# A change to a kernel

A Trainium2 kernel in raw Bass. Each change is traced through the code before it is run; then its result is given, and at the end why.

## The inputs

From the reference program:

~~~python
D_MODEL = 1024
BATCH = 1
SEQ = 256
DEPTH = 2
N_META = 16
N_HEADS = 16
N_KV_HEADS = 4
HEAD_DIM = 64
GROUP = N_HEADS // N_KV_HEADS
WINDOW = 128
BLOCK = 128
ATTN_SCALE = 1.0 / math.sqrt(HEAD_DIM)
Q_DIM = N_HEADS * HEAD_DIM
KV_DIM = N_KV_HEADS * HEAD_DIM
QKV_DIM = Q_DIM + 2 * KV_DIM
NEG_INF = -1e30
NUM_BUCKETS = 32
MAX_EXACT = NUM_BUCKETS // 2
MAX_DISTANCE = 128
RWKV_HEAD = 64
RWKV_HEADS = D_MODEL // RWKV_HEAD
D_DECAY_LORA = 64
D_AAA_LORA = 64
D_GATE_LORA = 160
GN_EPS = 64e-5
D_FF = int(round(8 * D_MODEL / 3 / 256)) * 256
N_EXPERTS = 8
TOP_K = 2
D_FF_EXPERT = 7 * D_MODEL // 2
ALPHA = (2 * DEPTH) ** 0.25
BETA = (8 * DEPTH) ** -0.25
LN_EPS = 1e-5
N_ATTN = (DEPTH + 1) // 2
N_RWKV = DEPTH // 2
kernel_name = "hybrid_swa_sink_rwkv7_moe_deepnorm"
~~~

The reference program's inputs, by name, type and shape:

~~~text
x: float32 [1, 256, 1024]
meta_tokens: float32 [16, 1024]
rel_bias: float32 [32, 16]
ln_mix_g: float32 [2, 1024]
ln_mix_b: float32 [2, 1024]
ln_ffn_g: float32 [2, 1024]
ln_ffn_b: float32 [2, 1024]
attn_w_qkv: float32 [1, 1024, 1536]
attn_b_qkv: float32 [1, 1536]
attn_sinks: float32 [1, 16]
attn_w_o: float32 [1, 1024, 1024]
rwkv_mu: float32 [1, 6, 1024]
rwkv_w0: float32 [1, 1024]
rwkv_w1: float32 [1, 1024, 64]
rwkv_w2: float32 [1, 64, 1024]
rwkv_a0: float32 [1, 1024]
rwkv_a1: float32 [1, 1024, 64]
rwkv_a2: float32 [1, 64, 1024]
rwkv_g1: float32 [1, 1024, 160]
rwkv_g2: float32 [1, 160, 1024]
rwkv_k_k: float32 [1, 1024]
rwkv_k_a: float32 [1, 1024]
rwkv_r_k: float32 [1, 16, 64]
rwkv_w_rkv: float32 [1, 3, 1024, 1024]
rwkv_lnx_g: float32 [1, 1024]
rwkv_lnx_b: float32 [1, 1024]
rwkv_w_o: float32 [1, 1024, 1024]
ffn_w_gu: float32 [1, 1024, 5632]
ffn_w_down: float32 [1, 2816, 1024]
moe_router: float32 [1, 1024, 8]
moe_w_gu: float32 [1, 8, 1024, 7168]
moe_w_down: float32 [1, 8, 3584, 1024]
~~~

## The kernel

This version passes the check below. Parts that the changes do not touch are left out, as marked.

~~~python
from contextlib import ExitStack
import numpy as np
import concourse.bass as bass
from concourse import mybir
from concourse.alu_op_type import AluOpType as ALU
F32, I32 = mybir.dt.float32, mybir.dt.int32
F32R = mybir.dt.float32r
ACT = mybir.ActivationFunctionType
AX = mybir.AxisListType
P = 128
D = 1024
KC = D // P
N_META, SEQ = 16, 256
T = N_META + SEQ
HEADS, KV_HEADS, HD = 16, 4, 64
# ... lines 16 to 37 left out
CH = 64
N_CH = -(-T // CH)
LEVELS = [2, 4, 8, 16, 32]
VECS = ["g0", "b0", "g1", "b1", "g2", "b2", "g3", "b3", "mu_r", "mu_k", "mu_v", "mu_w", "mu_a", "mu_g",
        "w0", "a0", "k_k", "k_a", "r_k", "lnx_g", "lnx_b", "b_q"]
VCOL = {n: KC * i for i, n in enumerate(VECS)}
VCOL["b_k"] = KC * len(VECS)
N_VEC = KC * len(VECS) + 2
def recurrence_order():
    def halves(names, c, i=0):
        return [(x, c, i, g) for x in names for g in range(2)]
    parts = {}
    for c in range(N_CH):
        more = ["bk"] if c < N_CH - 1 else []
        parts["first", c] = (halves(["b_ra", "k_ra", "l_v"] + more, c),
                             halves(["b_ra", "k_ra", "ttm0", "ttm", "tm0", "tm", "vnat"] + more, c))
        for i in range(len(levels_of(c))):
            parts["level", c, i] = (halves(["u"], c, i) + [(x, c, i, g) for g in range(2) for x in ("tu", "tut")],
# ... lines 56 to 67 stand in the diff
        while state or ahead:
            if state:
                order.append(state.pop(0))
            if ahead:
                order.append(ahead.pop(0))
    pe = [x for part in order for x in parts[part][0]]
    dve = [x for part in order for x in parts[part][1]]
    return order, {x: n + 1 for n, x in enumerate(pe)}, {x: n + 1 for n, x in enumerate(dve)}
def tokens_of(c):
# ... lines 77 to 87 stand in the diff
SL_GROUP = 4
CAP = 96
TOKENS = T - N_META
TT = TOKENS // P
PASSES = -(-TOKENS // CAP)
HALF = EXPERTS // 2 * CAP
JOBS = 2 * KC
# ... lines 95 to 102 left out
MASKS = ["low2", "low2T", "upper_eq", "upper"] + [f"off{b}" for b in LEVELS] + ["eye64"]
def build(nc, A, OUT):
    ctx = ExitStack()
    with ctx:
        def sb(name, shape, dtype=F32):
            return ctx.enter_context(nc.sbuf_tensor(name, shape, dtype))
        def sem(name):
            return ctx.enter_context(nc.semaphore(name))
# ... lines 111 to 115 left out
        rstd = sb("rstd", [P, T])
        eye = sb("eye", [P, P])
        ones_d = sb("ones_d", [P, P])
        same_head = sb("same_head", [P, P])
        mean_head = sb("mean_head", [P, P])
        vec = sb("vec", [P, N_VEC])
        wc = sb("wc", [P, KC, N_CH])
        flag = ctx.enter_context(nc.sbuf_tensor("flag", [P, 1], I32))
        with nc.sbuf_tensor("arena", [P, ARENA], F32) as arena, nc.sbuf_tensor("spare", [P, SPARE], F32) as spare:
# ... lines 125 to 130 left out
        PS = ctx.enter_context(nc.psum_tensor("PS", [P, 8, 512], F32))
        scratch = nc.dram_tensor("bias_lines", (HEADS, 2 * LINE), F32, kind="Internal").ap()
# ... lines 133 to 145 left out
        def v_of(name, m):
            return vec[:, VCOL[name] + m:VCOL[name] + m + 1]
        def v_all(name, n=T):
            return vec[:, VCOL[name]:VCOL[name] + KC].unsqueeze(2).broadcast_to([P, KC, n])
# ... lines 150 to 179 left out
        r_ = carve(0, KC, T)
        k_ = carve(2176, KC, T)
        v_ = carve(4352, KC, T)
        kk = carve(6528, KC, T)
# ... lines 184 to 186 left out
        OV = 15232
        mix_w, mix_a, mix_g = carve(0, KC, T), carve(2176, KC, T), carve(4352, KC, T)
        lora1 = carve(12928, KC, 288)
        g2 = carve(17408, 2, D)
        w2a2 = carve(19584, D)
        hidden = carve(6528, 3, T)
# ... lines 193 to 196 left out
        omk = carve(1856, KC, memory=spare)
        restart = carve(1856 + KC, 2, T, memory=spare)
        out_hi = rounded("out_hi", 2176, [P, KC, T])
        out_lo = rounded("out_lo", 4352, [P, KC, T])
        e1 = carve(OV + T * KC, KC, T)
        em = cum
# ... lines 203 to 236 left out
        before = next_of(EXPERTS, EXPERTS)
# ... lines 238 to 252 left out
        hi_free, slab_used = sem("rounded_weights_used"), sem("slab_multiplied")
# ... lines 254 to 256 left out
        mix_hi_set, mix_split = sem("mix_rounded"), sem("mix_split")
# ... lines 258 to 281 left out
        zsum = [sem(f"residual{i}_added") for i in range(4)]
        ln_pe = [sem(f"ln{i}_sums") for i in range(4)]
        ln_dve = [sem(f"ln{i}_vector_steps") for i in range(4)]
        ln_act = [sem(f"ln{i}_scalar_steps") for i in range(4)]
        mixed, xx_steps = sem("mixed"), sem("shift_steps")
        rkv_kept = sem("rkv_kept")
# ... lines 288 to 293 stand in the diff
        gn_dve, gn_act, gn_pe = sem("gn_vector_steps"), sem("gn_scalar_steps"), sem("gn_sums")
        rt_pe, rt_dve, rt_act = sem("router_products"), sem("router_vector_steps"), sem("router_scalar_steps")
        picked = sem("picks_built")
        yn_rounded, yn_split = sem("expert_out_rounded"), sem("expert_out_split")
        slots_ps, slots_kept = sem("slot_gates_in_psum"), sem("slot_gates_kept")
        put_ps, put_kept = sem("puts_in_psum"), sem("puts_kept")
# ... lines 300 to 332 left out
        def _(pool):
            pool.dma_start(bv[0:1, :], A["b_v"]).then_inc(s_bv, 16)
            pool.dma_start(sinks[:, :], A["sinks"].broadcast_to([P, HEADS])).then_inc(s_sinks, 16)
# ... lines 336 to 338 left out
            pool.dma_start(same_head[:, :], A["squares"][:, 2 * P:3 * P]).then_inc(s_const, 16)
# ... lines 340 to 345 left out
            pool.dma_start(scratch, line[0:HEADS, :])\
                .then_inc(s_line_out, 16)
            pool.wait_ge(s_line_out, 16)
            for t, (q0, qn, kn) in enumerate(Q_TILES):
                for s, k0, k1 in ((0, 0, N_META), (1, N_META, kn)):
                    src = bass.AP(tensor=scratch.tensor, offset=s * LINE + T - q0 - qn + k0,
                                  ap=[[1, qn], [2 * LINE, HEADS], [1, k1 - k0]])
                    pool.dma_start(bias_of(t)[0:qn, :, k0:k1], src).then_inc(s_bias[t], 16)
            pool.wait_ge(slab_used, SL_DN + 2)
# ... lines 355 to 360 stand in the diff
            pool.dma_start(places, A["places"][:, 0:PASSES * CAP + P]).then_inc(s_router, 16)
            pool.dma_start(ones[:, :], A["places"][:, PASSES * CAP + P:]).then_inc(s_router, 16)
        @block.tensor
        def _(pe):
            def products(n, b, width, pieces, tokens_stay=False, before=None):
                def mm(out, w, x, start, stop):
# ... lines 367 to 369 left out
                for i, (c, hi, lo, out, start, stop) in enumerate(pieces):
# ... lines 371 to 374 left out
                    last = mm(out, w, lo, False, False)
                last.then_inc(hi_free, 1)
                pe.wait_ge(slab_taken, n + 1)
                for c, hi, lo, out, start, stop in pieces:
                    last = mm(out, w_lo[:, b, width * c:width * (c + 1)], hi, False, stop)
                last.then_inc(slab_used, 1)
            def linear(base, outs, chunks, x_hi, x_lo, ready, kept=None, before_out=0):
                for n in range(base, base + outs * chunks // TILES):
# ... lines 383 to 389 left out
                    products(n, n % 2, P, [(t, x_hi(k), x_lo(k), PS[:, m, 0:T], k == 0, k == chunks - 1)
                                           for t, (m, k) in enumerate(tiles)], before=before)
# ... lines 392 to 407 left out
            for i in range(3):
                n = min(512, 2 * LINE - 512 * i)
                pe.matmul(PS[0:HEADS, i, 0:n], rbias[0:33, :], onehot[0:33, 512 * i:512 * i + n],
# ... lines 411 to 443 left out
            def parts(u):
                kn = Q_TILES[units[u][0]][2]
                return [(i, min(P, kn - P * i)) for i in range(-(-kn // P))]
            def probs_times_values(u):
# ... lines 448 to 452 left out
                for p in range(2):
                    g = 2 * (m // 4) + p
                    for i, n in parts(u):
                        mm = pe.matmul(PS[64 * p:64 * p + 64, 6 + u % 2, 0:qn], vn[0:n, i, 64 * g:64 * g + 64],
                                       prT[0:n, u % 2, p, i, 0:qn], start=i == 0, stop=i == len(parts(u)) - 1)
# ... lines 458 to 460 left out
            for u, (t, m) in enumerate(units):
# ... lines 462 to 467 left out
                for p in range(2):
                    for i, n in parts(u):
# ... lines 470 to 492 left out
            for k in range(KC):
                pe.wait_ge(mixed, k + 1)
# ... lines 495 to 498 left out
            for k in range(KC):
                pe.wait_ge(mixed, 8 + 2 * (k + 1))
                for p, x in ((0, mix_w), (1, mix_a)):
                    mm = pe.matmul(PS[64 * p:64 * p + 64, 4, 0:T], lora1[:, k, 64 * p:64 * p + 64], x[:, k, :],
                                   start=k == 0, stop=k == KC - 1)
            mm.then_inc(l1_ps, 1)
            def bank_free(i):
                if i >= 8:
                    x = ITEMS[i - 8][0] == "g"
# ... lines 508 to 523 stand in the diff
                        pe.matmul(PS[:, (i + p) % 8, 0:T], w2a2[64 * p:64 * p + 64, at],
                                  hidden[64 * p:64 * p + 64, 0, :], start=True, stop=True).then_inc(l2_ps, 1)
            def head_rows_of_k():
                pe.wait_ge(pre_act, PRE_A["square"])
                pe.wait_ge(rkv_kept, 16)
                for m in range(KC):
                    mm = pe.matmul(PS[0:HEADS, 7, 0:T], to_head[:, m, :], z[:, m, :], start=m == 0, stop=m == KC - 1)
                mm.then_inc(pre_pe, 1)
            def norms_of_k():
                pe.wait_ge(pre_dve, PRE["root"])
                pe.wait_ge(r_kept, 2)
                for m in range(6):
                    pe.matmul(PS[:, (4 + m) % 8, 0:T], from_head[:, m, :], rstd[0:HEADS, :], start=True, stop=True)
                for m in range(6, KC):
                    for i in range(2):
                        mm = pe.matmul(PS[:, 4 + 2 * (m - 6) + i, T:T + T // 2], from_head[:, m, :],
                                       rstd[0:HEADS, T // 2 * i:T // 2 * (i + 1)], start=True, stop=True)
                mm.then_inc(pre_pe, 1)
            for i in range(3):
                for n in range(SL_RKV + 4 * i, SL_RKV + 4 * (i + 1)):
                    base = SL_RKV + 4 * i
                    def before(t):
                        m, k = divmod((n - base) * TILES + t, KC)
                        if k == 0:
                            if i == 0:
                                bank_free(len(ITEMS) + m)
                            elif i == 1:
                                pe.wait_ge(rkv_kept, m + 1)
                            elif m < 4:
                                pe.wait_ge(rkv_kept, 8 + m + 1)
                            elif m < 6:
                                pe.wait_ge(r_kept, m - 1)
                            else:
                                pe.wait_ge(pre_dve, PRE["kk1"])
# ... lines 558 to 567 left out
            def head_sums(square, x, wait, value, done):
                pe.wait_ge(wait, value)
                for m in range(KC):
                    mm = pe.matmul(PS[:, m, 0:T], square, x(m), start=True, stop=True)
# ... lines 572 to 582 left out
            def per_head(g, b, n_out, width, *pairs, col=0):
                for m in range(4 * g, 4 * g + 4):
                    at = col + CH * (m - 4 * g)
# ... lines 586 to 589 left out
                mm.then_inc(c_pe, 1)
# ... lines 591 to 594 left out
            def with_r_kk(x, c, g, b):
# ... lines 596 to 602 left out
                mm.then_inc(c_pe, 1)
            def transposed(g, b, col, x, n):
                for m in range(4 * g, 4 * g + 4):
                    for p in range(2):
                        mm = pe.matmul(PS[64 * p:64 * p + n, b + g, col + CH * (m % 4):col + CH * (m % 4 + 1)],
# ... lines 608 to 610 left out
            state = lambda m, p: st[64 * p:64 * p + 64, m, :]
            order, _, DV = recurrence_order()
            def dv(g, name, c, i=0):
                pe.wait_ge(c_dve, DV[name, c, i, g])
            pe.wait_ge(r_kept, 8)
            pe.wait_ge(pre_dve, PRE["st"])
            for part, c, *level in order:
                n, q = tokens_of(c), c % 2
                last = len(levels_of(c)) - 1
                if part == "first":
                    A, B, K, V = (by_feature(x, c) for x in (kk, a_, k_, v_))
                    for g in range(2):
                        if c:
                            dv(g, "t+", c - 1, len(levels_of(c - 1)) - 1)
                        with_r_kk(a_, c, g, 0)
                    for g in range(2):
                        with_r_kk(k_, c, g, 2)
                    for g in range(2):
                        dv(g, "b_ra", c)
                        transposed(g, 0, 256, V, n)
                        per_head(g, 0, n, n, (A, B))
                    if c < N_CH - 1:
                        for g in range(2):
                            dv(g, "k_ra", c)
                            transposed(g, 2, 0, B, n)
                            transposed(g, 2, 256, K, n).then_inc(c_pe, 1)
                elif part == "level":
                    i = level[0]
                    ttc = by_token(ttm[q], c, n)
                    for g in range(2):
                        dv(g, "otm", c, i)
                        per_head(g, 0, n, n, (by_token(otm, c, n), by_token(tm[q], c, n)))
                    for g in range(2):
                        dv(g, "um", c, i)
                        per_head(g, 2, n, n, (ttc, by_token(um, c, n)))
                        per_head(g, 2, n, n, (by_token(um, c, n), ttc), col=256)
                elif part == "x":
                    pairs = [(by_token(mak[q], c, n), by_token(vnat[q], c, CH))]
                    if c:
                        pairs.append((by_feature(kk, c), state))
                    for g in range(2):
# ... lines 652 to 658 stand in the diff
                        dv(g, "xm", c)
                        dv(g, "t+", c, last)
                        per_head(g, 6, n, CH, (by_token(ttm[q], c, n), by_token(xm, c, CH)))
                elif part == "y":
                    pairs = [(by_token(sam, c, CH), by_token(mrb[q], c, n)),
                             (by_token(vnat[q], c, CH), by_token(mrk[q], c, n))]
                    if c:
# ... lines 666 to 677 stand in the diff
            head_sums(mean_head[:, :], lambda m: r_[:, m, :], c_dve, len(DV), gn_pe)
            head_rows(gn_act, 1, gn_pe)
            rows_to_features(gn_dve, 3, gn_pe)
            linear(SL_O2, 8, KC, lambda k: out_hi[:, k, :], lambda k: out_lo[:, k, :], (out_split, 1))
            layer_norm(2)
            pe.wait_ge(ln_act[2], LN_READY + 7)
            pe.wait_ge(s_router, 64)
            def tokens_at(t):
                return slice(N_META + P * t, N_META + P * (t + 1))
# ... lines 687 to 706 left out
            def gather(o):
                pe.wait_ge(hn_split, TT * o + TT)
                for j in range(JOBS):
# ... lines 710 to 712 left out
                    for i, (rows, kept, done) in enumerate(((hn_hi, x_hi_kept, x_hi_ps), (hn_lo, x_lo_kept, x_lo_ps))):
# ... lines 714 to 734 left out
            def scatter(q, e, part):
                pe.wait_ge(yn_split, 2 * q + (part + 1))
# ... lines 737 to 743 left out
            def expert(o, q, e):
# ... lines 745 to 759 left out
                for i in range(SL_EXPERT):
                    g, part = i // SL_GROUP, i % SL_GROUP
                    at = slice(CAP * e, CAP * (e + 1))
# ... lines 763 to 804 left out
        def _(act):
            def round_slab(n):
# ... lines 807 to 810 left out
                act.activation(w_hi[:, n % 2, :], ring[:, n % SLOTS, :], ACT.Copy).then_inc(hi_set, 1)
            def layer_norm(l):
                cols = columns_of(l)
                for k in range(KC):
                    act.wait_ge(ln_dve[l], k + 1)
                    act.activation(sq[:, k, cols], z[:, k, cols], ACT.Square).then_inc(ln_act[l], 1)
                act.wait_ge(ln_dve[l], 9)
                act.activation(rstd[:, cols], rstd[:, cols], ACT.Sqrt).then_inc(ln_act[l], 1)
# ... lines 819 to 826 left out
            for k in range(KC):
                act.activation(sq_r[:, k, :], h[:, k, :], ACT.Copy).then_inc(h_hi_set, 1)
# ... lines 829 to 831 left out
            for m in range(10):
                if m % 2 == 0:
                    round_slab(m // 2 + 2)
                act.wait_ge(slab_used, m // 2 + 1)
# ... lines 836 to 839 left out
            act.wait_ge(slab_used, SL_V + 1)
            for t in range(3):
                n = min(P, T - P * t)
                act.activation(vn[0:n, t, :], PS[0:n, 2 + t, 0:256], ACT.Copy).then_inc(qkv_kept, 1)
# ... lines 844 to 851 left out
            def keep_out(u):
# ... lines 853 to 855 left out
                act.activation(o_hi[:, m, q0:q0 + qn], PS[:, 6 + u % 2, 0:qn], ACT.Copy).then_inc(o_kept, 1)
            exps(0)
            for u, (t, m) in enumerate(units):
# ... lines 859 to 862 left out
                full, part = kn // P, kn % P
                src = PS[:, 4:6, 0:288].rearrange("p b (i q) -> p b i q", i=3)
                if full:
                    a = act.activation(prT[:, u % 2, :, 0:full, 0:qn], src[:, :, 0:full, qn - 1::-1], ACT.Copy)
                if part:
                    a = act.activation(prT[0:part, u % 2, :, full, 0:qn], src[0:part, :, full, qn - 1::-1], ACT.Copy)
# ... lines 869 to 875 left out
            def round_hidden(f):
                act.wait_ge(gu_free, f + 3)
                act.activation(dh_hi[:, f, :], dh[:, f % 2, :], ACT.Copy).then_inc(dense_hi, 1)
            for f in range(FT):
                round_slab(SL_GU + f + 2)
                act.wait_ge(slab_used, SL_GU + f + 1)
# ... lines 882 to 890 left out
            def round_mix(i, ks):
                for k in ks:
                    act.wait_ge(mixed, 24 + 8 * i + k + 1)
                    act.activation(mix_hi[i][:, k, :], mix[i][:, k, :], ACT.Copy).then_inc(mix_hi_set, 1)
            act.wait_ge(l1_ps, 1)
            act.activation(hidden[:, 1, :], PS[:, 2, 0:T], ACT.Sigmoid)
            act.activation(hidden[0:32, 2, :], PS[0:32, 3, 0:T], ACT.Sigmoid).then_inc(l1_kept, 1)
            act.wait_ge(l1_ps, 2)
            act.activation(hidden[0:64, 0, :], PS[0:64, 4, 0:T], ACT.Tanh)
            act.activation(hidden[64:128, 0, :], PS[64:128, 4, 0:T], ACT.Copy).then_inc(l1_kept, 1)
            for i, (name, m) in enumerate(ITEMS):
                if name == "g":
                    continue
                act.wait_ge(l2_ps, i + 1)
                out, bias = (cum, "w0") if name == "w" else (a_, "a0")
                act.activation(out[:, m, :], PS[:, i % 8, 0:T], ACT.Sigmoid, bias=v_of(bias, m)).then_inc(l2_kept, 1)
                if name == "a":
                    round_mix(0, [m])
            for j in range(12):
# ... lines 910 to 920 stand in the diff
                        act.activation((v_, k_)[j // 4][:, m, :], PS[:, m, 0:T], ACT.Copy).then_inc(rkv_kept, 1)
                if j in (0, 1):
                    round_mix(1, range(4 * j, 4 * j + 4))
                if j == 4:
                    act.wait_ge(pre_dve, PRE["scan1"])
                    act.activation(e1[:, :, :], cum[:, :, :], ACT.Exp, scale=-DECAY).then_inc(pre_act, 1)
                if j in (5, 6):
                    round_mix(2, range(4 * (j - 5), 4 * (j - 5) + 4))
# ... lines 929 to 944 stand in the diff
            act.wait_ge(gn_dve, 1)
            act.activation(sq[:, :, :], r_[:, :, 0:T], ACT.Square).then_inc(gn_act, 1)
            act.wait_ge(gn_dve, 2)
            act.activation(rstd[0:HEADS, :], rstd[0:HEADS, :], ACT.Sqrt).then_inc(gn_act, 1)
            round_slab(SL_O2 + 1)
            for k in range(KC):
                act.wait_ge(gn_dve, GN_OUT + 3 * (k + 1))
                act.activation(out_hi[:, k, :], r_[:, k, 0:T], ACT.Copy).then_inc(out_hi_set, 1)
# ... lines 953 to 955 left out
            def round_rows(o):
                for t in range(TT):
                    act.wait_ge(hn_ps, TT * o + (t + 1))
                    act.activation(hn_hi[:, t, :].rearrange("p (b c) -> p b c", b=2), PS[:, 2 * t:2 * t + 2, :],
                                   ACT.Copy).then_inc(hn_hi_set, 1)
            def keep_gathered(o):
                for j in range(JOBS):
                    half, k = divmod(j, KC)
                    act.wait_ge(x_hi_ps, JOBS * o + (j + 1))
                    act.activation(x_hi[:, k, HALF * half:HALF * (half + 1)], PS[:, 2 * (j % 4), 0:HALF],
                                   ACT.Copy).then_inc(x_hi_kept, 1)
            def round_expert_slab(q, i):
# ... lines 968 to 971 left out
                act.activation(w_hi[:, n % 2, :], ring[:, n % SLOTS, :], ACT.Copy).then_inc(hi_set, 1)
            def expert(o, q, e):
                for i in range(SL_EXPERT):
# ... lines 975 to 978 left out
                    if i % SL_GROUP == 3 and i // SL_GROUP < GROUPS:
                        g = i // SL_GROUP
                        act.wait_ge(slab_used, SL_EXPERT * q + (SL_MOE + SL_GROUP * g + 2))
# ... lines 982 to 984 left out
                    if e == 0 and i == SL_PUT + 2:
                        act.wait_ge(put_ps, o + 1)
                        for c in range(2):
                            act.activation(put[0:CAP, 4 * c:4 * c + 4, :].rearrange("p (b e) t -> p b (e t)", b=2),
                                           PS[0:CAP, 4 + 2 * c:6 + 2 * c, :], ACT.Copy).then_inc(put_kept, 1)
                    if i % SL_GROUP == 3 and 1 <= i // SL_GROUP <= GROUPS:
                        g = i // SL_GROUP - 1
                        act.wait_ge(hidT_ps, GROUPS * q + (g + 1))
                        act.activation(hid_hi[:, 4 * g:4 * g + 4, :].rearrange("p k c -> p (k c)"),
                                       PS[:, 4 + g % 2, 0:4 * CAP], ACT.Copy).then_inc(hid_hi_set, 1)
            def round_out(q, e):
                act.wait_ge(slab_used, SL_EXPERT * q + (SL_MOE + SL_EXPERT))
                for i in range(2):
                    act.activation(yn_hi[0:CAP, GROUP * i:GROUP * (i + 1)], PS[0:CAP, 6 + i, :], ACT.Copy,
                                   scale=slot_gate[0:CAP, e:e + 1]).then_inc(yn_rounded, 1)
# ... lines 1000 to 1022 left out
        def _(dve):
            class Steps:
                def __init__(self, s, n=0):
                    self.s, self.n = s, n
                def step(self, ins):
                    self.n = self.n + 1
                    ins.then_inc(self.s, 1)
                    dve.wait_ge(self.s, self.n)
                def mark(self, ins):
                    self.n = self.n + 1
                    ins.then_inc(self.s, 1)
            tt = lambda o, a, b, op=ALU.mult: dve.tensor_tensor(out=o, in0=a, in1=b, op=op)
            def split_slab(n):
                dve.wait_ge(hi_set, n + 1)
                if n >= 2:
                    dve.wait_ge(slab_used, n - 1)
                tt(w_lo[:, n % 2, :], ring[:, n % SLOTS, :], w_hi[:, n % 2, :].bitcast(F32), ALU.subtract)\
                    .then_inc(slab_taken, 1)
            def left(lo, x, hi, wait, value, done):
                dve.wait_ge(wait, value)
                tt(lo, x, hi.bitcast(F32), ALU.subtract).then_inc(done, 1)
            def residual(l, base, chunks):
                slabs = KC * chunks // TILES
                for n in range(slabs):
                    dve.wait_ge(slab_used, base + n + 1)
                    for m in range(KC):
                        if (chunks * (m + 1) - 1) // TILES == n:
                            dve.scalar_tensor_tensor(out=z[:, m, :], in0=h[:, m, :], scalar=ALPHA, in1=PS[:, m, 0:T],
                                                     op0=ALU.mult, op1=ALU.add).then_inc(zsum[l], 1)
# ... lines 1052 to 1067 left out
            for i in range(3):
                n = min(512, 2 * LINE - 512 * i)
                dve.wait_ge(s_line_ps, i + 1)
                dve.tensor_copy(line[0:HEADS, 512 * i:512 * i + n], PS[0:HEADS, i, 0:n]).then_inc(s_line, 1)
# ... lines 1072 to 1122 left out
            for f in range(FT):
# ... lines 1124 to 1127 left out
                tt(gu[:, :], sg[:, :], PS[:, 2 * (f % 2), 0:T]).then_inc(dense_gate, 1)
                dve.wait_ge(dense_gate, f + 1)
                tt(dh[:, f % 2, :], gu[:, :], PS[:, 2 * (f % 2) + 1, 0:T]).then_inc(gu_free, 1)
# ... lines 1131 to 1136 left out
            def shift(k):
                dve.wait_ge(ln_act[1], LN_READY + k)
                tt(z[:, k, 1:T], h[:, k, 0:T - 1], h[:, k, 1:T], ALU.subtract)
                s.mark(dve.tensor_scalar(z[:, k, 0:1], h[:, k, 0:1], -1.0, None, ALU.mult))
            def mixture(out, name, k):
                dve.scalar_tensor_tensor(out=out[:, k, :], in0=z[:, k, :], scalar=v_of(name, k),
                                         in1=h[:, k, :], op0=ALU.mult, op1=ALU.add).then_inc(mixed, 1)
            def split_mix(i, k):
                dve.wait_ge(mixed, 24 + 8 * i + k + 1)
                left(mix_lo[i][:, k, :], mix[i][:, k, :], mix_hi[i][:, k, :], mix_hi_set, 8 * i + k + 1, mix_split)
            def keep_gate(m):
                i = ITEMS.index(("g", m))
                dve.wait_ge(l2_ps, i + 1)
                dve.tensor_copy(g_[:, m, :], PS[:, i % 8, 0:T]).then_inc(g_kept, 1)
            shift(0)
            for k in range(KC):
                if k + 1 < KC:
                    shift(k + 1)
                dve.wait_ge(xx_steps, k + 1)
                mixture(mix_g, "mu_g", k)
            for k in range(KC):
                mixture(mix_w, "mu_w", k)
# ... lines 1159 to 1169 stand in the diff
            def pre(name, ins):
                s.step(ins)
                assert s.n == PRE[name], name
            def keep_r(m):
                dve.wait_ge(pre_act, PRE_A["e1"])
                tt(r_[:, m, :], PS[:, R_BANK[m], 0:T], e1[:, m, :]).then_inc(r_kept, 1)
            pre("omk", dve.tensor_scalar(omk, vec[:, VCOL["k_a"]:VCOL["k_a"] + KC], -1.0, 1.0, ALU.mult, ALU.add))
            pre("restart", dve.memset(restart[:, :, :], 1.0))
            for c in range(N_CH):
                i = dve.memset(restart[:, :, CH * c:CH * c + 1], 0.0)
            pre("starts", i)
            for j in range(12):
# ... lines 1182 to 1187 left out
                if j in (1, 2):
                    for k in range(4 * (j - 1), 4 * j):
                        split_mix(1, k)
                if j in (2, 3):
                    dve.wait_ge(l2_kept, 16)
                    for k in range(4 * (j - 2), 4 * (j - 1), 2):
                        i = dve.tensor_tensor_scan(flat(cum[:, k:k + 2, :]), flat(restart), flat(cum[:, k:k + 2, :]),
                                                   0.0, ALU.mult, ALU.add)
                    pre(f"scan{j - 2}", i)
                if j in (4, 5):
                    for k in range(4 * (j - 4), 4 * (j - 4) + 4):
                        mixture(mix[2], "mu_r", k)
                if j in (5, 6):
                    for k in range(4 * (j - 5), 4 * (j - 4)):
                        split_mix(2, k)
# ... lines 1203 to 1224 stand in the diff
                    keep_r(3)
                    dve.wait_ge(pre_pe, 2)
                    s.mark(tt(kk[:, 0:4, :], kk[:, 0:4, :], PS[:, 4:8, 0:T]))
                    s.mark(tt(kk[:, 4:6, :], kk[:, 4:6, :], PS[:, 0:2, 0:T]))
                    parts = kk[:, 6:8, :].rearrange("p m (i t) -> p (m i) t", i=2)
                    pre("kk2", tt(parts, parts, PS[:, 4:8, T:T + T // 2]))
                    pre("a", dve.scalar_tensor_tensor(out=a_[:, :, :], in0=a_[:, :, :], scalar=-1.0, in1=kk[:, :, :],
                                                      op0=ALU.mult, op1=ALU.mult))
                    for c in range(N_CH):
                        t = CH * c + tokens_of(c)
                        i = tt(kk[:, :, CH * c + 1:t], kk[:, :, CH * c + 1:t], e1[:, :, CH * c:t - 1])
                    pre("kk_e1", i)
                    pre("wc", dve.tensor_copy(wc[:, :, 0:N_CH - 1], e1[:, :, CH - 1:CH * (N_CH - 1):CH]))
                if j > 9:
                    dve.wait_ge(slab_used, n + 1)
                    keep_r(2 * j - 16)
                    keep_r(2 * j - 15)
            dve.wait_ge(r_kept, 8)
            pre("st", dve.memset(st[:, :, :], 0.0))
            order, PT, DV = recurrence_order()
            steps = []
            def step(ins):
                ins.then_inc(c_dve, 1)
                steps.append(ins)
            def begin():
                if len(steps) > 1:
                    dve.wait_ge(c_dve, len(steps) - 1)
# ... lines 1252 to 1254 left out
            for part, c, *level in order:
                n, q = tokens_of(c), c % 2
                i = level[0] if level else 0
                def both(product, out, a, b=None, op=ALU.mult, width=n):
                    for g in range(2):
                        one(g, product, out, a, b, op, width)
                def one(g, product, out, a, b=None, op=ALU.mult, width=n):
# ... lines 1262 to 1265 left out
                    if product:
                        dve.wait_ge(c_pe, PT[product, c, i, g])
                    begin()
                    step(dve.tensor_copy(half(out), half(a)) if b is None else tt(half(out), half(a), half(b), op))
                if part == "first":
                    at = MASKS.index("upper_eq")
                    wide = [P, 2, KC // 2, n]
                    for x, out, b in (("b_ra", b_ra[q], 0), ("k_ra", k_ra[q], 2)):
                        for g in range(2):
                            dve.wait_ge(c_pe, PT[x, c, 0, g])
                            begin()
                            step(tt(out[:, :, 4 * g:4 * g + 4, 0:n],
                                    PS[:, b + g, :].rearrange("p (m k t) -> p k m t", k=2, m=4)[:, :, :, 0:n],
                                    masks[:, at:at + 2, 0:n].unsqueeze(2).broadcast_to(wide)))
# ... lines 1280 to 1283 left out
                    for g in range(2):
                        begin()
                        step(dve.tensor_copy(vnat[q][:, 4 * g:4 * g + 4, :],
                                             PS[:, g, 256:512].rearrange("p (m t) -> p m t", m=4)))
                    if c < N_CH - 1:
                        for g in range(2):
                            dve.wait_ge(c_pe, PT["bk", c, 0, g])
                            begin()
                            step(dve.tensor_copy(bk_nat[q][:, :, 4 * g:4 * g + 4, :],
                                                 PS[:, 2 + g, :].rearrange("p (k m t) -> p k m t", k=2, m=4)))
                elif part == "level":
                    both(None, otm, ltm[q], mask(f"off{LEVELS[i]}", n))
                    both("u", um, 0)
                    for g in range(2):
                        dve.wait_ge(c_pe, PT["tut", c, i, g])
# ... lines 1299 to 1321 stand in the diff
            dve.wait_ge(c_dve, len(DV))
            s = Steps(gn_dve)
            y = r_[:, :, :]
            dve.wait_ge(c_pe, len(PT))
            split_slab(SL_O2)
            dve.wait_ge(gn_pe, 1)
            s.step(tt(y, y, PS[:, :, 0:T], ALU.subtract))
            dve.wait_ge(gn_pe, 2)
            s.mark(dve.tensor_scalar(rstd[0:HEADS, :], PS[0:HEADS, 0, 0:T], 1.0 / HD, GN_EPS, ALU.mult, ALU.add))
            dve.wait_ge(gn_act, 2)
            s.step(dve.reciprocal(rstd[0:HEADS, :], rstd[0:HEADS, :]))
# ... lines 1333 to 1335 left out
            for k in range(KC):
                yk = r_[:, k, 0:T]
                s.step(dve.scalar_tensor_tensor(out=yk, in0=yk, scalar=v_of("lnx_g", k), in1=PS[:, k, 0:T],
                                                op0=ALU.mult, op1=ALU.mult))
                s.step(dve.scalar_tensor_tensor(out=yk, in0=yk, scalar=v_of("lnx_b", k), in1=z[:, k, :],
                                                op0=ALU.add, op1=ALU.add))
                s.mark(tt(yk, yk, g_[:, k, :]))
                if k:
                    dve.wait_ge(gn_dve, s.n - 3)
                    left(out_lo[:, k - 1, :], r_[:, k - 1, 0:T], out_hi[:, k - 1, :], out_hi_set, k, out_split)
            dve.wait_ge(gn_dve, s.n)
            left(out_lo[:, KC - 1, :], r_[:, KC - 1, 0:T], out_hi[:, KC - 1, :], out_hi_set, KC, out_split)
            residual(2, SL_O2, KC)
            layer_norm(2)
            def split_expert_slab(q, i):
                n = SL_MOE + i
                dve.wait_ge(hi_set, SL_EXPERT * q + (n + 1))
                dve.wait_ge(slab_used, SL_EXPERT * q + (n - 1))
                tt(w_lo[:, n % 2, :], ring[:, n % SLOTS, :], w_hi[:, n % 2, :].bitcast(F32), ALU.subtract)\
# ... lines 1355 to 1361 left out
            s.step(dve.tensor_copy(lg[:, :, :], PS[:, 6, 0:TT * EXPERTS].rearrange("p (t e) -> p t e", t=TT)))
            four = [P, TT, EXPERTS, EXPERTS]
            other, own = lg[:, :, :].unsqueeze(2).broadcast_to(four), lg[:, :, :].unsqueeze(3).broadcast_to(four)
            s.step(tt(cmp_b[:, :, :, :], other, own, ALU.is_equal))
            s.step(tt(cmp_b[:, :, :, :], cmp_b[:, :, :, :], before[:, :, :].unsqueeze(1).broadcast_to(four)))
            s.step(tt(cmp_a[:, :, :, :], other, own, ALU.is_gt))
            s.step(tt(cmp_a[:, :, :, :], cmp_a[:, :, :, :], cmp_b[:, :, :, :], ALU.add))
            s.step(dve.tensor_reduce(out=sel[:, :, :], in_=cmp_a[:, :, :, :], axis=AX.X, op=ALU.add))
            s.step(dve.tensor_scalar(sel[:, :, :], sel[:, :, :], 2.0, None, ALU.is_lt))
# ... lines 1371 to 1381 left out
            def build_picks(first):
                four = [P, TT, EXPERTS // 2, CAP]
                for half in range(2):
                    at = slice(4 * half, 4 * half + 4)
                    tt(pick[:, :, at, :], first.unsqueeze(1).unsqueeze(1).broadcast_to(four),
                       place[:, :, at].unsqueeze(3).broadcast_to(four), ALU.is_equal).then_inc(picked, 1)
# ... lines 1388 to 1410 left out
            def keep_slot_gates(o):
                dve.wait_ge(slots_ps, o + 1)
                at = 2 * EXPERTS + 1
                dve.tensor_copy(slot_gate[0:CAP, :], PS[0:CAP, 4, 0:at * EXPERTS - EXPERTS:at]).then_inc(pads, 1)
# ... lines 1415 to 1417 left out
            def split_out(q, e):
                for i in range(2):
                    at = slice(GROUP * i, GROUP * (i + 1))
# ... lines 1421 to 1424 left out
            def add_out(q, part):
                dve.wait_ge(scattered, 2 * q + (part + 1))
                for i in range(2):
                    m = 4 * part + 2 * i
                    at = z[:, m:m + 2, N_META:T]
                    tt(at, at, PS[:, 4 + i, :].rearrange("p (m t) -> p m t", m=2), ALU.add).then_inc(zsum[3], 1)
            def expert(o, q, e):
                for i in range(SL_EXPERT):
# ... lines 1433 to 1441 left out
                    if i % SL_GROUP == 0 and 0 <= g < GROUPS:
                        dve.wait_ge(gated, GROUPS * q + (g + 1))
                        tt(gue[0:CAP, :], sge[0:CAP, :], PS[0:CAP, 2 * (g % 2), :]).then_inc(gate_used, 1)
                    if i % SL_GROUP == 1 and 0 <= g < GROUPS:
                        dve.wait_ge(gate_used, GROUPS * q + (g + 1))
                        dve.wait_ge(slab_used, SL_EXPERT * q + (SL_MOE + SL_GROUP * g + 4))
# ... lines 1448 to 1455 left out
            dve.tensor_scalar(z[:, :, N_META:T], h[:, :, N_META:T], ALPHA, None, ALU.mult).then_inc(zsum[3], 1)
# ... lines 1457 to 1511 left out
    before = np.broadcast_to((np.arange(8)[None, :] < np.arange(8)[:, None]).astype(np.float32), (P, 8, 8))
# ... lines 1513 to 1525 left out
def layout(x, meta_tokens, rel_bias, ln_mix_g, ln_mix_b, ln_ffn_g, ln_ffn_b, attn_w_qkv, attn_b_qkv, attn_sinks,
# ... lines 1527 to 1534 left out
    parts = [slabs_of(tiles_of(np.concatenate([wq, wk], 1))), v_slab, slabs_of(tiles_of(attn_w_o[0][feats])),
# ... lines 1536 to 1571 left out
~~~

## The check

Each version is built for the chip and then run in the instruction-level simulator with its race detector on. The run must end, and the outputs must be finite and agree with the reference within bounds. A version can fail by a data race, a semaphore race, a deadlock, NaN or inf, wrong values, a read of memory that it has not written, or a refusal by the build. The simulator fills memory that was never written with NaN and refuses most reads of bytes that still belong to an earlier tile.

## Change 1, to the kernel above

~~~diff
--- before.py
+++ after.py
@@ -56,12 +56,15 @@
                                     halves(["otm", "um", "t+"], c, i))
         parts["x", c] = halves(["x"], c), halves(["xm"], c)
         parts["sa", c] = halves(["sa"], c), halves(["sam"], c)
-        parts["y", c] = halves(["y"], c), halves(["y"], c) + halves(["bonus"], c)
-        parts["rk", c] = [], [("rk", c, 0, 0), ("rkr", c, 0, 0)]
+        parts["y", c] = halves(["y"], c), halves(["y"], c)
+        for i in range(2):
+            parts[f"bonus{i}", c] = [("bonus", c, i, 0)], [("bonus", c, i, 0)]
         parts["s", c] = halves(["s"], c), halves(["st0", "st"], c)
     order = [("first", 0)] + [("level", 0, i) for i in range(len(levels_of(0)))]
     for c in range(N_CH):
-        state = [("x", c), ("rk", c), ("sa", c), ("y", c)] + ([("s", c)] if c < N_CH - 1 else [])
+        state = [("x", c), ("sa", c), ("y", c)] + ([("s", c)] if c < N_CH - 1 else [])
+        if c == N_CH - 1:
+            state[1:1], state[3:3] = [("bonus0", c)], [("bonus1", c)]
         ahead = []
         if c + 1 < N_CH:
             ahead = [("first", c + 1)] + [("level", c + 1, i) for i in range(len(levels_of(c + 1)))]
@@ -77,11 +80,11 @@
     return min(CH, T - CH * c)
 def levels_of(c):
     return [b for b in LEVELS if b < tokens_of(c)]
-PRE = {n: i + 1 for i, n in enumerate(["omk", "restart", "starts", "scan0", "scan1", "a_em", "k_em", "k", "sums",
-                                       "root", "kk0", "kk1", "kk2", "a", "kk_e1", "wc", "st"])}
-PRE_A = {n: i + 1 for i, n in enumerate(["e1", "em", "em_omk", "kk", "square", "sqrt"])}
-ITEMS = [("g", 0), ("g", 1)] + [x for m in range(KC) for x in
-                                [("w", m), ("a", m)] + ([("g", m + 2)] if m + 2 < KC else [])]
+PRE = {n: i + 1 for i, n in enumerate(["omk", "restart", "starts", "scan0", "scan1", "a_em", "sums", "k_em",
+                                       "root", "k", "kk0", "kk1", "kk2", "a", "kk_e1", "wc", "st"])}
+PRE_A = {n: i + 1 for i, n in enumerate(["e1", "em", "square0", "square", "kk", "em_omk", "sqrt"])}
+ITEMS = [(x, m) for x, ms in (("wa", (0, 1)), ("g", (0, 1, 2, 3)), ("wa", (2, 3)), ("g", (4, 5, 6, 7)),
+                              ("wa", (4, 5, 6, 7))) for m in ms for x in x]
 R_BANK = [0, 1, 2, 3, 2, 3, 0, 1]
 GROUP = 512
 GROUPS = D_FFE // GROUP
@@ -288,6 +291,7 @@
         l1_ps, l1_kept = sem("lora_in_psum"), sem("lora_kept")
         l2_ps, l2_kept, g_kept = sem("lora_out_in_psum"), sem("lora_wa_kept"), sem("lora_g_kept")
         r_kept = sem("r_times_decay_kept")
+        rk_steps, rk_set = sem("receptance_times_key"), sem("bonus_terms_set")
         pads = sem("pads_cleared")
         pre_dve, pre_act, pre_pe = sem("prep_vector_steps"), sem("prep_scalar_steps"), sem("prep_sums")
         c_dve, c_pe = sem("chunk_vector_steps"), sem("chunk_products")
@@ -355,6 +359,13 @@
             pool.dma_start(lora1[:, :, :], A["lora1"]).then_inc(s_lora1, 16)
             pool.dma_start(w2a2, A["lora2"][:, 0, :]).then_inc(s_lora2, 16)
             pool.dma_start(g2[:, :, :], A["lora2"][:, 1:3, :]).then_inc(s_lora2, 16)
+            pool.wait_ge(r_kept, 8)
+            pool.wait_ge(pre_dve, PRE["st"])
+            for c in range(N_CH):
+                at = (slice(None), slice(None), slice(CH * c, CH * c + tokens_of(c)))
+                pool.tensor_tensor(out=z[at], in0=r_[at], in1=k_[at], op=ALU.mult).then_inc(rk_steps, 1)
+                pool.wait_ge(rk_steps, c + 1)
+                pool.tensor_tensor(out=z[at], in0=z[at], in1=v_all("r_k", tokens_of(c)), op=ALU.mult)                    .then_inc(rk_set, 1)
             pool.wait_ge(slab_used, SL_MOE)
             pool.dma_start(router[:, :, :], A["router"]).then_inc(s_router, 16)
             pool.dma_start(before[:, :, :], A["before"]).then_inc(s_router, 16)
@@ -508,16 +519,18 @@
                     pe.wait_ge(g_kept if x else l2_kept,
                                len([0 for y in ITEMS[:i - 7] if (y[0] == "g") == x]))
             pe.wait_ge(s_lora2, 32)
-            pe.wait_ge(l1_kept, 1)
+            pe.wait_ge(l1_kept, 2)
             for i, (name, m) in enumerate(ITEMS):
                 at = slice(P * m, P * (m + 1))
-                if name == "g":
-                    bank_free(i)
-                    pe.matmul(PS[:, i % 8, 0:T], g2[:, 0, at], hidden[:, 1, :], start=True, stop=False)
-                    pe.matmul(PS[:, i % 8, 0:T], g2[0:32, 1, at], hidden[0:32, 2, :], start=False, stop=True)\
-                        .then_inc(l2_ps, 1)
+                if name == "g" and m % 4 == 0:
+                    for j in range(4):
+                        bank_free(i + j)
+                        pe.matmul(PS[:, (i + j) % 8, 0:T], g2[:, 0, P * (m + j):P * (m + j + 1)], hidden[:, 1, :],
+                                  start=True, stop=False)
+                    for j in range(4):
+                        pe.matmul(PS[:, (i + j) % 8, 0:T], g2[0:32, 1, P * (m + j):P * (m + j + 1)],
+                                  hidden[0:32, 2, :], start=False, stop=True).then_inc(l2_ps, 1)
                 elif name == "w":
-                    pe.wait_ge(l1_kept, 2)
                     bank_free(i)
                     bank_free(i + 1)
                     for p in range(2):
@@ -652,7 +665,7 @@
                         dv(g, "vnat", c)
                         if c:
                             dv(g, "st", c - 1)
-                            dv(g, "bonus", c - 1)
+                            dv(g, "y", c - 1)
                         per_head(g, 4, n, CH, *pairs)
                 elif part == "sa":
                     for g in range(2):
@@ -666,12 +679,19 @@
                         pairs.append((state, by_feature(r_, c)))
                     for g in range(2):
                         dv(g, "sam", c)
-                        dv(0, "rkr", c)
-                        for m in range(4 * g, 4 * g + 4):
-                            pe.matmul(PS[:, 4 + g, 256 + CH * (m % 4):256 + CH * (m % 4) + n], same_head[:, :],
-                                      z[:, m, CH * c:CH * c + n], start=True, stop=True)
                         per_head(g, 4, 64, n, *pairs)
-                elif part == "s":
+                elif part[:-1] == "bonus":
+                    i = int(part[-1])
+                    pe.wait_ge(rk_set, N_CH)
+                    for g in range(2):
+                        if i:
+                            dv(0, "bonus", c, 0)
+                        else:
+                            dv(g, "t+", c, last)
+                    for m in range(4):
+                        mm = pe.matmul(PS[:, m, 0:T], same_head[:, :], z[:, 4 * i + m, :], start=True, stop=True)
+                    mm.then_inc(c_pe, 1)
+                else:
                     for g in range(2):
                         per_head(g, 6, 64, CH, (by_token(bnat[q], c, CH), by_token(sam, c, CH)),
                                  (by_token(knat[q], c, CH), by_token(vnat[q], c, CH)))
@@ -910,11 +930,6 @@
                 n = SL_RKV + j
                 if n + 2 < SL_O2:
                     round_slab(n + 2)
-                if j == 7:
-                    act.wait_ge(pre_dve, PRE["a_em"])
-                    for k in range(KC):
-                        a = act.activation(em[:, k, :], em[:, k, :], ACT.Copy, scale=omk[:, k:k + 1])
-                    a.then_inc(pre_act, 1)
                 if j < 8:
                     act.wait_ge(slab_used, n + 1)
                     for m in (2 * j % 8, 2 * j % 8 + 1):
@@ -929,16 +944,23 @@
                 if j == 5:
                     act.wait_ge(pre_act, PRE_A["e1"])
                     act.activation(em[:, :, :], cum[:, :, :], ACT.Exp, scale=DECAY).then_inc(pre_act, 1)
+                if j in (6, 7):
+                    act.wait_ge(mixed, 48)
+                    act.wait_ge(rkv_kept, 8 + 4 * (j - 5))
+                    for k in range(4 * (j - 6), 4 * (j - 5)):
+                        a = act.activation(z[:, k, :], k_[:, k, :], ACT.Square, scale=v_of("k_k", k))
+                    a.then_inc(pre_act, 1)
                 if j == 7:
-                    act.wait_ge(rkv_kept, 16)
                     for k in range(KC):
                         a = act.activation(kk[:, k, :], k_[:, k, :], ACT.Copy, scale=v_of("k_k", k))
                     a.then_inc(pre_act, 1)
-                    act.wait_ge(mixed, 48)
-                    act.wait_ge(pre_act, PRE_A["kk"])
-                    act.activation(z[:, :, :], kk[:, :, :], ACT.Square).then_inc(pre_act, 1)
-            act.wait_ge(pre_dve, PRE["sums"])
-            act.activation(rstd[0:HEADS, :], rstd[0:HEADS, :], ACT.Sqrt).then_inc(pre_act, 1)
+                    act.wait_ge(pre_dve, PRE["a_em"])
+                    for k in range(KC):
+                        a = act.activation(em[:, k, :], em[:, k, :], ACT.Copy, scale=omk[:, k:k + 1])
+                    a.then_inc(pre_act, 1)
+                if j == 8:
+                    act.wait_ge(pre_dve, PRE["sums"])
+                    act.activation(rstd[0:HEADS, :], rstd[0:HEADS, :], ACT.Sqrt).then_inc(pre_act, 1)
             act.wait_ge(c_dve, len(recurrence_order()[2]))
             act.wait_ge(c_pe, len(recurrence_order()[1]))
             round_slab(SL_O2)
@@ -1159,11 +1181,13 @@
                 mixture(mix_a, "mu_a", k)
             for k in range(KC):
                 mixture(mix[0], "mu_v", k)
-                if k in (4, 6):
-                    keep_gate((k - 4) // 2)
-            for k in range(KC):
-                if k + 2 < KC:
-                    keep_gate(k + 2)
+            for m in range(4):
+                keep_gate(m)
+            for k in range(2):
+                split_mix(0, k)
+            for m in range(4, 8):
+                keep_gate(m)
+            for k in range(2, KC):
                 split_mix(0, k)
             s = Steps(pre_dve)
             flat = lambda x: x.rearrange("p a b -> p (a b)")
@@ -1203,22 +1227,20 @@
                 if j == 6:
                     dve.wait_ge(pre_act, PRE_A["em"])
                     pre("a_em", tt(a_[:, :, :], a_[:, :, :], em[:, :, :]))
-                if j == 7:
+                if j == 8:
+                    dve.wait_ge(slab_used, n + 1)
+                    keep_r(0)
+                    keep_r(1)
+                    dve.wait_ge(pre_pe, 1)
+                    s.mark(dve.tensor_scalar(rstd[0:HEADS, :], PS[0:HEADS, 7, 0:T], 1e-24, None, ALU.max))
                     dve.wait_ge(pre_act, PRE_A["em_omk"])
                     for k in range(KC):
                         i = dve.scalar_tensor_tensor(out=em[:, k, :], in0=a_[:, k, :], scalar=v_of("k_a", k),
                                                      in1=em[:, k, :], op0=ALU.mult, op1=ALU.add)
                     pre("k_em", i)
-                if j == 8:
-                    dve.wait_ge(slab_used, n + 1)
-                    keep_r(0)
-                    keep_r(1)
-                    dve.wait_ge(pre_act, PRE_A["kk"])
-                    pre("k", tt(k_[:, :, :], k_[:, :, :], em[:, :, :]))
-                    dve.wait_ge(pre_pe, 1)
-                    s.mark(dve.tensor_scalar(rstd[0:HEADS, :], PS[0:HEADS, 7, 0:T], 1e-24, None, ALU.max))
                     dve.wait_ge(pre_act, PRE_A["sqrt"])
                     pre("root", dve.reciprocal(rstd[0:HEADS, :], rstd[0:HEADS, :]))
+                    pre("k", tt(k_[:, :, :], k_[:, :, :], em[:, :, :]))
                 if j == 9:
                     dve.wait_ge(slab_used, n + 1)
                     keep_r(2)
@@ -1299,23 +1321,19 @@
                         begin()
                         t = t_both[q][:, :, 4 * g:4 * g + 4, 0:n]
                         step(tt(t, t, PS[:, 2 + g, :].rearrange("p (k m t) -> p k m t", k=2, m=4)[:, :, :, 0:n], ALU.add))
-                elif part == "rk":
-                    rk = z[:, :, CH * c:CH * c + n]
-                    begin()
-                    step(tt(rk, r_[:, :, CH * c:CH * c + n], k_[:, :, CH * c:CH * c + n]))
-                    dve.wait_ge(c_dve, len(steps))
-                    step(tt(rk, rk, v_all("r_k", n)))
                 elif part == "x":
                     both("x", xm, 4, width=CH)
                 elif part == "sa":
                     both("sa", sam, 6, width=CH)
                 elif part == "y":
+                    dve.wait_ge(rk_set, c + 1)
                     both("y", r_[:, :, CH * c:CH * c + n], 4)
-                    for g in range(2):
-                        at = (slice(None), slice(4 * g, 4 * g + 4), slice(CH * c, CH * c + n))
-                        begin()
-                        step(tt(z[at], PS[:, 4 + g, 256:512].rearrange("p (m t) -> p m t", m=4)[:, :, 0:n], v_[at]))
-                elif part == "s":
+                elif part[:-1] == "bonus":
+                    i = int(part[-1])
+                    dve.wait_ge(c_pe, PT["bonus", c, i, 0])
+                    begin()
+                    step(tt(z[:, 4 * i:4 * i + 4, :], PS[:, 0:4, 0:T], v_[:, 4 * i:4 * i + 4, :]))
+                else:
                     both("s", st, st, 6, ALU.add, width=CH)
                     both(None, st, st, wc[:, :, c:c + 1].broadcast_to([P, KC, CH]), width=CH)
             assert len(steps) == len(DV)
~~~

### Trace

1. The hunks, in order.
- `recurrence_order`: the "rk" part goes; `bonus0` and `bonus1` enter the last chunk's `state`.
- `PRE`, `PRE_A`: names reordered, and `square0` added to `PRE_A`. `ITEMS`: rebuilt as one comprehension over ("wa", ms) and ("g", ms).
- New semaphores `rk_steps`, `rk_set`. The Pool engine computes r·k·r_k into `z`.
- TensorE LoRA loop: waits for `l1_kept` 2 up front; g items run in fours; banks are `i % 8`; it touches `l2_ps`, `l2_kept`, `g_kept`.
- TensorE recurrence: "x" waits for "y" of c-1; the bonus products move to banks 0 to 3.
- ScalarE: `square0` is new; `square`, `kk`, `em_omk` and `sqrt` are moved.
- VectorE: `keep_gate` and `split_mix` reordered; `sums`, `k_em`, `root`, `k` reordered; bonus steps replace "rk".

2. `recurrence_order`. With c = N_CH-1 = 4 (T = 272, CH = 64, 16 tokens), `state` is [x, sa, y]. The insert at 1 gives [x, bonus0, sa, y]; the insert at 3 gives [x, bonus0, sa, bonus1, y]. The keys ("bonus", 4, 0, 0) and ("bonus", 4, 1, 0) enter both the product and the vector list once. The TensorE branch issues one `mm.then_inc(c_pe, 1)` per part and VectorE one `step`, so these counts agree.

3. `PRE` and `PRE_A`. ScalarE issues e1 at j=4, em at 5, square0 at 6, square then kk then em_omk at 7, and sqrt at 8, matching the list. VectorE issues sums (the `s.mark`), k_em, root, k at j=8 after a_em, also matching. The two lists hold.

4. `ITEMS` is the next place:
`[(x, m) for x, ms in (...) for m in ms for x in x]`.
Is `x` still "wa" when the second `m` starts? All clauses of a comprehension share one scope, and the innermost `for x in x` rebinds `x`. At m=0 it iterates "wa" and yields w, a, leaving x = "a". At m=1 the iterable is now "a", yielding only ("a", 1). For "g" the rebinding is harmless, since "g" iterates to itself.

5. The list by hand:
- 0 to 2: w0, a0, a1
- 3 to 6: g0, g1, g2, g3
- 7 to 9: w2, a2, a3
- 10 to 13: g4, g5, g6, g7
- 14 to 18: w4, a4, a5, a6, a7

That is 19 items instead of 24. The items w1, w3, w5, w6 and w7 do not exist.

6. Increments of `l2_ps` on TensorE. A "g" item with `m % 4 == 0` issues four matmuls with `.then_inc(l2_ps, 1)`; the other g items do nothing. A "w" item runs `for p in range(2)` with one increment each, for itself and the following a. An "a" item matches neither branch. The total is 2 (w0) + 4 (g0) + 2 (w2) + 4 (g4) + 2 (w4) = 14.

7. Waits on ScalarE: `act.wait_ge(l2_ps, i + 1)` for every non-g item. Items i=0 and 1 need 1 and 2. Item i=2 (a1) needs 3, met by g0's increment, though bank 2 then holds no a1 product. Item i=7 needs 8, i=8 needs 9, i=9 needs 10. Item i=14 (w4) needs 15.

8. Can TensorE reach 14, or does it stop sooner? w2 at i=7 calls `bank_free(8)`: `l2_kept` at least 1, met by item 0. The g4 group at i=10 calls `bank_free(10)`: three non-g items in `ITEMS[:3]`, and ScalarE has passed i=2. `bank_free(11)` to `bank_free(13)` need `g_kept` 1, 2, 3; VectorE's `keep_gate(0)` to `keep_gate(2)` wait for `l2_ps` 4, 5, 6, which stands at 8 after w2. w4 at i=14 needs `g_kept` 4 and, for i=15, `l2_kept` 4. `keep_gate(3)` waits for 7 and item 7 waits for 8, both met. So `l2_ps` ends at 14, and no later printed line increments it.

9. ScalarE thus stands at `act.wait_ge(l2_ps, 15)` for ever, with `l2_kept` at 6. VectorE's gates g4 to g7 wait for 11 to 14 and pass. VectorE needs `split_mix(0, 4)`, hence `mix_hi_set` 5, but `round_mix(0, [4])` follows item a4, which is never reached. Even past that, `dve.wait_ge(l2_kept, 16)` asks for 16 where the list holds only 11 non-g items.

10. Could a race precede the stop? After the loop, TensorE calls `bank_free(len(ITEMS) + m)`. For m=0 that is `bank_free(19)`, which looks at item 11, a g, and waits for `g_kept` 6. Bank 0 was last read by ScalarE for item 8 (a2), and that wait does not cover this read. The v product's first matmul into bank 0 could therefore be unordered with it. Whether that matmul issues depends on its operand waits, in lines 367 to 374 and 558 to 567, which are left out. The question stays open as a possible earlier meeting.

11. The Pool products. `pool.wait_ge(r_kept, 8)` and `PRE["st"]` precede them; the second multiply waits on `rk_steps`, c+1. Both operands lie in SBUF, which GPSIMD may read. VectorE overwrites `r_` in "y" only after `dve.wait_ge(rk_set, c + 1)`, and that increment follows the first multiply of chunk c through the `rk_steps` wait. The read before overwrite is closed.

12. Bonus banks. Products go to banks 0 to 3 after "t+" of both halves at the last level, by which point VectorE has emptied banks 0 to 3. `bonus1` waits for `dv(0, "bonus", c, 0)`. The broad z write waits for the `bonus` product. These close.

13. The removed "bonus" wait in "x". The per-chunk bonus no longer sits in bank 4, and `dv(g, "y", c - 1)` covers the remaining reader of bank 4+g. `same_head` is still the stationary operand, and `z` is complete through `rk_set` N_CH.

14. The g group's open accumulations: four groups start in four different banks before any finishes. The Trainium skill's page on PSUM says the first matmul clears bits only in its own bank, so the second matmuls add correctly. This interleaving is sound.

15. Weighing. The shadowed `x` leaves 14 increments against a wait for 15, on every schedule, and ScalarE, VectorE and TensorE cannot proceed past it. The race on bank 0 rests on lines not printed. Values would also be wrong, from the stale banks 2 and 1, but the outputs are never reached. The forecast is that the run hangs in the LoRA section.

Verdict before the run: it deadlocks (chance of passing: 2 in 100).

### Result

The version failed with a data race.

~~~text
PsumBankConflict: PSUM bank conflict (core 0): PE WRITE(PS) and the earlier Activation READ(PS) both use PSUM bank 0, partitions 0-31, and nothing orders them: the earlier instruction is Activation instruction #275 and engine PE is only synchronized with Activation instructions through #274.
Prior Instruction I-17906 : ACT Activation wait:S[lora_out_in_psum]>=9 out=[dt.float32@arena_set+9248:[[28800, 128], [1, 272]]] in=[dt.float32@PS_set:[[4096, 128], [1, 272]], dt.float32@vec_set+122:[[178, 128], [1, 1]], 1, 0] func=ActivationFunctionType.Sigmoid  update:S[lora_wa_kept]++1
Current Instruction I-2051 :  PE Matmult wait:S[mix_split]>=1 out=[dt.float32@PS_set:[[4096, 128], [1, 272]]] in=[dt.float32r@sq_rounded_set:[[2176, 128], [1, 272]], dt.float32r@w_hi_set+2048:[[4096, 128], [1, 128]]] start_tensor_calc=True stop_tensor_calc=False tile_size=(128, 128) tile_position=(0, 0) 
~~~

## Trying a fix

Steps 4 and 10 hold. ScalarE instruction #275, waiting for `lora_out_in_psum` 9, is item 8 reading bank 0; PE's matmul, waiting for `mix_split` 1, is ordered only through #274. The repair gives the `ITEMS` comprehension's inner loop its own name, restoring 24 items.

~~~diff
--- before.py
+++ after.py
@@ -84,6 +84,6 @@
                                        "root", "k", "kk0", "kk1", "kk2", "a", "kk_e1", "wc", "st"])}
 PRE_A = {n: i + 1 for i, n in enumerate(["e1", "em", "square0", "square", "kk", "em_omk", "sqrt"])}
-ITEMS = [(x, m) for x, ms in (("wa", (0, 1)), ("g", (0, 1, 2, 3)), ("wa", (2, 3)), ("g", (4, 5, 6, 7)),
-                              ("wa", (4, 5, 6, 7))) for m in ms for x in x]
+ITEMS = [(x, m) for names, ms in (("wa", (0, 1)), ("g", (0, 1, 2, 3)), ("wa", (2, 3)), ("g", (4, 5, 6, 7)),
+                                  ("wa", (4, 5, 6, 7))) for m in ms for x in names]
 R_BANK = [0, 1, 2, 3, 2, 3, 0, 1]
 GROUP = 512
~~~

With 24 items, `l2_ps` reaches 24, `l2_kept` 16 and `g_kept` 8. `bank_free(24)` now looks at item 16, w4, the last user of bank 0, and waits for `l2_kept` 9; the later banks follow alike. The wait for `l2_kept` 16 is met. The new gate and split order has no printed cycle. The remaining risk is a fault in the Pool products or the bonus banks, which the first stop hid, but their printed waits close. Chance of passing: 88 in 100.

The patched version passed the check.

The run confirms that the patched version ends, free of races and with values within the check's bounds; it was not run on a chip. The patch cures the fault: it gives the list that the bank waits index its 24 entries again, and edits no line that waits. It gives up nothing of the change. The moved Pool products, bonus banks and gate order passed together with it, so no hunk is proven alone.

## Why change 1 failed

The bank of an item is its position modulo 8, and `bank_free(len(ITEMS) + m)` stands for bank m only if the length is a multiple of 8; with 19 it looks at a user of another bank. The Trainium skill's page on PSUM asks that engines be ordered by bank and quadrant. The original 24 entries protected the same call.

A chip could raise `PSUM_COLLISION` or return wrong data if the accesses overlap.

The trace in hindsight. Steps 4 and 5 found the cause, and step 10 named the exact pair. It then left that pair open because "lines 367 to 374 and 558 to 567" were left out, and step 15 ranked the hang first. The assumption was that the matmul might not issue before everything stops.

Printed lines speak for it issuing. By step 8, TensorE itself does not stop at the LoRA items. `g_kept` 6 needs `keep_gate(4)` and `keep_gate(5)`, which wait for `l2_ps` 11 and 12 out of 14. VectorE runs `split_mix(0, k)` for k = 0 and 1 between `keep_gate(3)` and `keep_gate(4)`, so the first mix operand can be ready while ScalarE waits for 15. The waits on the weight slab stand partly in left-out lines; the reported matmul shows that they were met. The run reported that matmul, so "TensorE cannot proceed past it", as step 15 has it, is false for the first product.

The counts 19, 14, 11 and 6 recount correctly. The hang would be a second consequence of the same list, which the race forestalled; the patched version lacks it, with 24 increments and 16 kept w and a items.

To carry over. When a change rebuilds a list whose length and positions select PSUM banks and wait values, list its entries and check every wait that indexes it, those after the loop included; if a hang is also found, trace how far the other engines run before it, since an unordered access there can be reported first.
